# Tail of the expert phase: split load and evacuation of the last down-projection chunk, and one combined guard around the rarely needed work

A Trainium2 kernel in Tile, reviewed for correctness before it was run.

## The reference

~~~python
import math
import jax, jax.numpy as jnp
from jax import lax
import numpy as np
D_MODEL = 2048
BATCH = 1
SEQ = 256
DEPTH = 1
MLA_HEADS = 8
MLA_NOPE = 128
MLA_ROPE = 64
MLA_QK = MLA_NOPE + MLA_ROPE
MLA_V = 128
Q_LORA = 512
KV_LORA = 256
ROPE_THETA = 10000.0
Q_BLOCK = 128
ML_HEADS = 8
ML_DQK = 128
ML_DV = 128
ML_CONV = 4
ML_CHUNK = 64
F_BIAS_LO = 3.0
F_BIAS_HI = 6.0
MLA_W = MLA_HEADS * MLA_V
ML_W = ML_HEADS * ML_DV
N_GROUPS = 4
EXP_PER_GROUP = 8
N_EXPERTS = N_GROUPS * EXP_PER_GROUP
TOP_K = 2
D_FF_EXPERT = 512
EPS = 1e-6
IN_SIZES = (Q_LORA, KV_LORA, MLA_ROPE, 2 * ML_HEADS * ML_DQK, ML_HEADS * ML_DV, ML_W, ML_HEADS, ML_HEADS, D_MODEL, D_MODEL)
IN_COLS = Q_LORA + KV_LORA + MLA_ROPE + 2 * ML_HEADS * ML_DQK + ML_HEADS * ML_DV + ML_W + 2 * ML_HEADS + 2 * D_MODEL
kernel_name = "hybrid_mla_mlstm_hmoe_adaln"
def rmsnorm(x, g):
    xf = x.astype(jnp.float32)
    xf = xf * lax.rsqrt(jnp.mean(xf * xf, axis=-1, keepdims=True) + EPS)
    return (xf * g.astype(jnp.float32)).astype(x.dtype)
def rope_tables(positions):
    inv = ROPE_THETA ** (-jnp.arange(0, MLA_ROPE, 2, dtype=jnp.float32) / MLA_ROPE)
    ang = positions.astype(jnp.float32)[..., None] * inv
    return jnp.cos(ang), jnp.sin(ang)
def apply_rope(t, cos, sin):
    cos = cos[:, :, None, :].astype(t.dtype)
    sin = sin[:, :, None, :].astype(t.dtype)
    t1, t2 = jnp.split(t, 2, axis=-1)
    return jnp.concatenate([t1 * cos - t2 * sin, t1 * sin + t2 * cos], axis=-1)
def causal_conv(u, w, b):
    C = u.shape[-1]
    out = lax.conv_general_dilated(u, w[:, None, :].astype(u.dtype), window_strides=(1,), padding=((ML_CONV - 1, 0),), dimension_numbers=('NWC', 'WIO', 'NWC'), feature_group_count=C)
    return out + b.astype(u.dtype)
def mla_attention(cq, ckv, kpe, cos, sin, q_a_norm_g, w_uq, kv_a_norm_g, w_ukv, q_norm_g, k_norm_g):
    B, S, _ = cq.shape
    q = (rmsnorm(cq, q_a_norm_g) @ w_uq).reshape(B, S, MLA_HEADS, MLA_QK)
    kv = (rmsnorm(ckv, kv_a_norm_g) @ w_ukv).reshape(B, S, MLA_HEADS, MLA_NOPE + MLA_V)
    k_nope, v = kv[..., :MLA_NOPE], kv[..., MLA_NOPE:]
    k = jnp.concatenate([k_nope, jnp.broadcast_to(kpe[:, :, None, :], (B, S, MLA_HEADS, MLA_ROPE))], axis=-1)
    q = rmsnorm(q, q_norm_g)
    k = rmsnorm(k, k_norm_g)
    q = jnp.concatenate([q[..., :MLA_NOPE], apply_rope(q[..., MLA_NOPE:], cos, sin)], axis=-1)
    k = jnp.concatenate([k[..., :MLA_NOPE], apply_rope(k[..., MLA_NOPE:], cos, sin)], axis=-1)
    nb = S // Q_BLOCK
    q_blocks = q.reshape(B, nb, Q_BLOCK, MLA_HEADS, MLA_QK).transpose(1, 0, 2, 3, 4)
    key_pos = jnp.arange(S)
    scale = MLA_QK ** -0.5
    def attend(args):
        q_blk, blk = args
        s = jnp.einsum('bqhd,bkhd->bhqk', q_blk, k).astype(jnp.float32) * scale
        q_pos = blk * Q_BLOCK + jnp.arange(Q_BLOCK)
        s = jnp.where(key_pos[None, :] <= q_pos[:, None], s, -jnp.inf)
        p = jax.nn.softmax(s, axis=-1).astype(v.dtype)
        return jnp.einsum('bhqk,bkhd->bqhd', p, v)
    o = lax.map(attend, (q_blocks, jnp.arange(nb)))
    return o.transpose(1, 0, 2, 3, 4).reshape(B, S, MLA_W)
def mlstm_chunkwise(q, k, v, i_pre, f_pre):
    B, S, H, _ = q.shape
    nc = S // ML_CHUNK
    f32 = jnp.float32
    def chunks(t):
        return t.astype(f32).reshape(B, nc, ML_CHUNK, H, -1).transpose(1, 0, 3, 2, 4)
    def gate_chunks(t):
        return t.astype(f32).reshape(B, nc, ML_CHUNK, H).transpose(1, 0, 3, 2)
    qc = chunks(q)
    kc = chunks(k) * (ML_DQK ** -0.5)
    vc = chunks(v)
    log_i = gate_chunks(i_pre)
    b_cum = jnp.cumsum(gate_chunks(jax.nn.log_sigmoid(f_pre.astype(f32))), axis=-1)
    causal = jnp.tril(jnp.ones((ML_CHUNK, ML_CHUNK), dtype=bool))
    def step(carry, inp):
        C, n, m = carry
        q_, k_, v_, b_, li = inp
        log_w = jnp.where(causal, b_[..., :, None] - b_[..., None, :] + li[..., None, :], -jnp.inf)
        log_inter = b_ + m[..., None]
        m_t = jnp.maximum(jnp.max(log_w, axis=-1), log_inter)
        w = jnp.exp(log_w - m_t[..., None])
        a = jnp.exp(log_inter - m_t)
        s = jnp.einsum('bhtd,bhsd->bhts', q_, k_) * w
        num = jnp.einsum('bhts,bhse->bhte', s, v_) + a[..., None] * jnp.einsum('bhtd,bhde->bhte', q_, C)
        den = jnp.sum(s, axis=-1) + a * jnp.einsum('bhtd,bhd->bht', q_, n)
        h = num / jnp.maximum(jnp.abs(den), jnp.exp(-m_t))[..., None]
        b_last = b_[..., -1]
        log_g = b_last[..., None] - b_ + li
        m_new = jnp.maximum(b_last + m, jnp.max(log_g, axis=-1))
        g = jnp.exp(log_g - m_new[..., None])
        decay = jnp.exp(b_last + m - m_new)
        C = decay[..., None, None] * C + jnp.einsum('bhs,bhsd,bhse->bhde', g, k_, v_)
        n = decay[..., None] * n + jnp.einsum('bhs,bhsd->bhd', g, k_)
        return (C, n, m_new), h
    init = (jnp.zeros((B, H, ML_DQK, ML_DV), f32), jnp.zeros((B, H, ML_DQK), f32), jnp.zeros((B, H), f32))
    _, h = lax.scan(step, init, (qc, kc, vc, b_cum, log_i))
    return h.transpose(1, 0, 3, 2, 4).reshape(B, S, H, ML_DV).astype(v.dtype)
def hybrid_mixer(h, cos, sin, w_in, q_a_norm_g, w_uq, kv_a_norm_g, w_ukv, q_norm_g, k_norm_g, conv_w, conv_b, b_mlstm_gates, mlstm_norm_g, w_proj_a, w_proj_b, w_out):
    B, S, _ = h.shape
    proj = h @ w_in
    split_at = np.cumsum(IN_SIZES)[:-1].tolist()
    cq, ckv, kpe, ml_qk, ml_v, ml_o, ml_i, ml_f, g_a, g_b = jnp.split(proj, split_at, axis=-1)
    out_a = mla_attention(cq, ckv, kpe, cos, sin, q_a_norm_g, w_uq, kv_a_norm_g, w_ukv, q_norm_g, k_norm_g)
    qk = jax.nn.silu(causal_conv(ml_qk, conv_w, conv_b))
    ml_q, ml_k = jnp.split(qk, 2, axis=-1)
    ml_q = ml_q.reshape(B, S, ML_HEADS, ML_DQK)
    ml_k = ml_k.reshape(B, S, ML_HEADS, ML_DQK)
    ml_v = ml_v.reshape(B, S, ML_HEADS, ML_DV)
    i_pre = ml_i + b_mlstm_gates[0].astype(ml_i.dtype)
    f_pre = ml_f + b_mlstm_gates[1].astype(ml_f.dtype)
    hm = mlstm_chunkwise(ml_q, ml_k, ml_v, i_pre, f_pre)
    hm = rmsnorm(hm, mlstm_norm_g.reshape(ML_HEADS, ML_DV)).reshape(B, S, ML_W) * jax.nn.sigmoid(ml_o)
    mixed = jax.nn.sigmoid(g_a) * (out_a @ w_proj_a) + jax.nn.sigmoid(g_b) * (hm @ w_proj_b)
    return mixed @ w_out
def hier_moe(h, w_group, b_group, w_router, b_router, w_gate_e, w_up_e, w_down_e):
    B, S, D = h.shape
    t = h.reshape(B * S, D)
    T = t.shape[0]
    g_logits = (t @ w_group).astype(jnp.float32) + b_group.astype(jnp.float32)
    g_prob = jax.nn.softmax(g_logits, axis=-1)
    g_sel = jnp.argmax(g_logits, axis=-1)
    g_w = jnp.take_along_axis(g_prob, g_sel[:, None], axis=-1)[:, 0]
    e_logits = ((t @ w_router).astype(jnp.float32) + b_router.astype(jnp.float32)).reshape(T, N_GROUPS, EXP_PER_GROUP)
    e_in = jnp.take_along_axis(e_logits, g_sel[:, None, None], axis=1)[:, 0]
    top_p, top_i = lax.top_k(jax.nn.softmax(e_in, axis=-1), TOP_K)
    weights = g_w[:, None] * top_p / jnp.sum(top_p, axis=-1, keepdims=True)
    expert_idx = g_sel[:, None] * EXP_PER_GROUP + top_i
    comb = jnp.sum(jax.nn.one_hot(expert_idx, N_EXPERTS, dtype=jnp.float32) * weights[..., None], axis=1).astype(t.dtype)
    out = jnp.zeros_like(t)
    for gi in range(N_GROUPS):
        sl = slice(gi * EXP_PER_GROUP, (gi + 1) * EXP_PER_GROUP)
        hg = jnp.einsum('td,edf->tef', t, w_gate_e[sl])
        hu = jnp.einsum('td,edf->tef', t, w_up_e[sl])
        act = jax.nn.silu(hg) * hu * comb[:, sl, None]
        out = out + jnp.einsum('tef,efd->td', act, w_down_e[sl])
    return out.reshape(B, S, D)
def setup_inputs(seed: int = 0) -> dict:
    key = jax.random.key(seed)
    ks = jax.random.split(key, 32)
    L = DEPTH
    f32 = jnp.float32
    def nrm(k, shape, fan_in):
        return jax.random.normal(k, shape, f32) * (fan_in ** -0.5)
    def gain(k, shape):
        return 1.0 + 0.02 * jax.random.normal(k, shape, f32)
    def bias(k, shape, s=0.01):
        return s * jax.random.normal(k, shape, f32)
    f_bias = jnp.linspace(F_BIAS_LO, F_BIAS_HI, ML_HEADS, dtype=f32)
    b_mlstm_gates = jnp.stack([bias(ks[13], (L, ML_HEADS), 0.1), f_bias[None, :] + bias(ks[14], (L, ML_HEADS), 0.1)], axis=1)
    positions = jnp.arange(SEQ, dtype=jnp.int32)[None, :] + jax.random.randint(ks[2], (BATCH, 1), 0, 1024, dtype=jnp.int32)
    return {
        "x": jax.random.normal(ks[0], (BATCH, SEQ, D_MODEL), f32),
        "c": jax.random.normal(ks[1], (BATCH, D_MODEL), f32),
        "positions": positions,
        "w_ada": nrm(ks[3], (L, D_MODEL, 6 * D_MODEL), D_MODEL),
        "b_ada": bias(ks[4], (L, 6 * D_MODEL), 0.02),
        "norm_mix_g": gain(ks[5], (L, D_MODEL)),
        "w_in": nrm(ks[6], (L, D_MODEL, IN_COLS), D_MODEL),
        "q_a_norm_g": gain(ks[7], (L, Q_LORA)),
        "w_uq": nrm(ks[8], (L, Q_LORA, MLA_HEADS * MLA_QK), Q_LORA),
        "kv_a_norm_g": gain(ks[9], (L, KV_LORA)),
        "w_ukv": nrm(ks[10], (L, KV_LORA, MLA_HEADS * (MLA_NOPE + MLA_V)), KV_LORA),
        "q_norm_g": gain(ks[11], (L, MLA_QK)),
        "k_norm_g": gain(ks[12], (L, MLA_QK)),
        "conv_w": nrm(ks[15], (L, ML_CONV, 2 * ML_HEADS * ML_DQK), ML_CONV),
        "conv_b": bias(ks[16], (L, 2 * ML_HEADS * ML_DQK)),
        "b_mlstm_gates": b_mlstm_gates,
        "mlstm_norm_g": gain(ks[17], (L, ML_W)),
        "w_proj_a": nrm(ks[18], (L, MLA_W, D_MODEL), MLA_W),
        "w_proj_b": nrm(ks[19], (L, ML_W, D_MODEL), ML_W),
        "w_out": nrm(ks[20], (L, D_MODEL, D_MODEL), D_MODEL),
        "norm_ffn_g": gain(ks[21], (L, D_MODEL)),
        "w_group": nrm(ks[22], (L, D_MODEL, N_GROUPS), D_MODEL),
        "b_group": bias(ks[23], (L, N_GROUPS)),
        "w_router": nrm(ks[24], (L, D_MODEL, N_EXPERTS), D_MODEL),
        "b_router": bias(ks[25], (L, N_EXPERTS)),
        "w_gate_e": nrm(ks[26], (L, N_EXPERTS, D_MODEL, D_FF_EXPERT), D_MODEL),
        "w_up_e": nrm(ks[27], (L, N_EXPERTS, D_MODEL, D_FF_EXPERT), D_MODEL),
        "w_down_e": nrm(ks[28], (L, N_EXPERTS, D_FF_EXPERT, D_MODEL), D_FF_EXPERT),
    }
def reference(x, c, positions, w_ada, b_ada, norm_mix_g, w_in, q_a_norm_g, w_uq, kv_a_norm_g, w_ukv, q_norm_g, k_norm_g, conv_w, conv_b, b_mlstm_gates, mlstm_norm_g, w_proj_a, w_proj_b, w_out, norm_ffn_g, w_group, b_group, w_router, b_router, w_gate_e, w_up_e, w_down_e):
    cos, sin = rope_tables(positions)
    cond = jax.nn.silu(c)
    for l in range(DEPTH):
        mod = cond @ w_ada[l] + b_ada[l]
        sh_a, sc_a, gt_a, sh_m, sc_m, gt_m = [m[:, None, :] for m in jnp.split(mod, 6, axis=-1)]
        h = rmsnorm(x, norm_mix_g[l]) * (1.0 + sc_a) + sh_a
        x = x + gt_a * hybrid_mixer(h, cos, sin, w_in[l], q_a_norm_g[l], w_uq[l], kv_a_norm_g[l], w_ukv[l], q_norm_g[l], k_norm_g[l], conv_w[l], conv_b[l], b_mlstm_gates[l], mlstm_norm_g[l], w_proj_a[l], w_proj_b[l], w_out[l])
        h = rmsnorm(x, norm_ffn_g[l]) * (1.0 + sc_m) + sh_m
        x = x + gt_m * hier_moe(h, w_group[l], b_group[l], w_router[l], b_router[l], w_gate_e[l], w_up_e[l], w_down_e[l])
    return x
_drawn_inputs = setup_inputs
def setup_inputs(seed=0):
    import zlib
    import numpy as np
    out = dict(_drawn_inputs(seed))
    spreads = {}
    factors = {'q_a_norm_g': 8.0,
     'kv_a_norm_g': 8.0,
     'q_norm_g': 3.9,
     'k_norm_g': 8.0,
     'conv_b': 57.441,
     'mlstm_norm_g': 23.039,
     'b_group': 36.65,
     'norm_ffn_g': 3.729,
     'b_router': 8.0}
    for name, (base, spread) in spreads.items():
        noise = np.random.default_rng([zlib.crc32(name.encode()), seed]).standard_normal(out[name].shape)
        drawn = base * np.exp(spread * noise) if base else spread * noise
        out[name] = __import__('jax').numpy.asarray(drawn.astype(out[name].dtype))
    for name, factor in factors.items():
        out[name] = (out[name] * factor).astype(out[name].dtype)
    return out
~~~

## The kernel before

This version passed the check below.

Parts that the change does not touch are left out, as marked.

~~~python
from contextlib import ExitStack
import numpy as np
import concourse.bass as bass
import concourse.tile as tile
from concourse import mybir
from concourse._compat import with_exitstack
F32 = mybir.dt.float32
F32R = mybir.dt.float32r
I32 = mybir.dt.int32
U32 = mybir.dt.uint32
AF = mybir.ActivationFunctionType
ALU = mybir.AluOpType
AX = mybir.AxisListType
PSUM = bass.MemoryType.PSUM
P = 128
T = 256
D = 2048
KT = D // P
H = 8
EPS = 1e-6
NE = 32
NEG = -1.0e30
HEAD_QK = 4
A2_BUFS = 25
B2 = 10
SKIP = [0, 1]
BIG2 = 4
RING = 7
EARLY = (1, 1)
AHEAD2 = 6
AHEAD_B = 2
TURN0 = 0
FIRST = "prrrtrtrtrtr"
HTURN = [1, 1]
HEAVY_SHARE = 0.2
W4 = 3
AHEAD = 6
AH0 = 0
ADA_NUM = 2.9
ADA_DEN = 7
GATE_AHEAD = 8
ADA_SKIP = 12
HEAD_N = 7 + HEAD_QK
WHOLE = 8
# ... lines 45 to 50 left out
COLS, NCOLS = _slots(("b_ada", 96), ("mix_g", 16), ("qa_g", 4), ("kva_g", 2), ("qn_g", 1), ("qr_g", 1), ("kn_g", 1),
                     ("kr_g", 1), ("conv_w", 64), ("conv_b", 16), ("ml_g", 8), ("ffn_g", 16), ("gate_b", 16),
                     ("route_b", 36), ("inv", 1), ("cond", 16))
CONST, NCONST = _slots(("ident", 128), ("ustrict", 128), ("iota1", 128), ("giota", 32), ("eiota", 32),
                       ("ltmask", 32), ("static", 32), ("ecol", 1), ("scol", 1))
MASKS, NMASKS = _slots(("causal", 128), ("mask_st", 384), ("upper", 256), ("rot", 128), ("dup", 128), ("sel8", 64), ("sel2", 8))
DENSE = 0
HEAVY = [("dense", 0)]
LIGHT = [("stack", 1, 2)] + [("stack", r, 4) for r in (3, 7, 11, 15, 19, 23)]
LAST = ("stack", 27, 4)
@with_exitstack
def decoder_layer_kernel(ctx, tc, xT, c, pos, cols_d, const_d, mask_d, w_ada, w_head, w_half, w_blk, w_mlv, w_pa, w_pb, w_out,
# ... lines 63 to 66 left out
    keep = ctx.enter_context(tc.tile_pool(name="keep", bufs=1))
    psum = ctx.enter_context(tc.tile_pool(name="psum", bufs=8, space=PSUM))
    big = ctx.enter_context(tc.tile_pool(name="big", bufs=9))
    w4 = ctx.enter_context(tc.tile_pool(name="w4", bufs=W4))
    gx = ctx.enter_context(tc.tile_pool(name="gx", bufs=8))
    def bank(name):
        return psum.tile([P, 512], F32, name=name, tag="bank")
    def u8(name, dt=F32):
        return big.tile([P, 2048], dt, name=name, tag="u8")
    def w8(name, dt=F32):
        return w4.tile([P, 2048], dt, name=name, tag="w8")
# ... lines 78 to 81 left out
    xs = keep.tile([P, KT, T], F32, name="xs")
    cols = keep.tile([P, NCOLS], F32, name="cols")
    const = keep.tile([P, NCONST], F32, name="const")
    mod = keep.tile([P, 96], F32, name="mod")
    gs = keep.tile([P, 2, KT], F32, name="gs")
    bada1 = keep.tile([P, 96], F32, name="bada1")
    epsc = keep.tile([P, 1], F32, name="epsc")
    ones = keep.tile([P, P], F32, name="ones")
    rstd2 = keep.tile([P, T], F32, name="rstd2")
    warm = keep.tile([P, 1], F32, name="warm")
    lcol = keep.tile([36, 1], F32, name="lcol")
    lg = keep.tile([P, 2, 40], F32, name="lg")
# ... lines 94 to 119 left out
    def ada_bias(a, b):
        vec.tensor_tensor(mod[:, a:b], mod[:, a:b], col("b_ada", a, b - a), op=ALU.add)
    def ada_gain(which, k0, k1, base, g):
        s = slice(base + k0, base + k1)
        if k1 - k0 == 1:
# ... lines 125 to 132 left out
    a1 = phase_a.enter_context(tc.tile_pool(name="a1", bufs=1))
    a2 = phase_a.enter_context(tc.tile_pool(name="a2", bufs=A2_BUFS))
    masks = a1.tile([P, NMASKS], F32, name="masks")
# ... lines 136 to 138 left out
    def t2(name, dt=F32):
        return a2.tile([P, 512], dt, name=name, tag="t2")
    def tx(name, which, dt=F32):
        return gx.tile([P, 516], dt, name=name, tag=which)
    def pairx(name, which, dt=F32):
        return by2(tx(name, which, dt)[:, :512])
    def pair(name, dt=F32):
# ... lines 146 to 155 left out
    def split_act(src, name, make=None):
# ... lines 157 to 159 left out
        return hi, lo
    def mm3(out, wh, wl, xh, xl, first, last):
        pe.matmul(out, wh, xh, start=first, stop=False)
        pe.matmul(out, wh, xl, start=False, stop=False)
# ... lines 164 to 285 left out
    def rope_tables():
        pi = a2.tile([P, T], I32, name="pi", tag="t2")
# ... lines 288 to 363 left out
    SC = 192.0 ** -0.5
    sel2 = a1.tile([40, 8], F32R, name="sel2")
    def sel(h):
        return sel2[:, h:h + 1].to_broadcast([40, P])
    def split_rows(src):
        n = src.shape[-1]
        r = a2.tile([40, 512], F32R, name="hl", tag="t2")[:, :n]
# ... lines 371 to 373 left out
        return r
    def head_stat(which, pr, sq, extra):
        for h in range(2):
            p0 = 64 * h
# ... lines 378 to 396 left out
    def q_gemm():
        for ch in (2, 0, 1):
            raw = load(w_uq[ch])
            for half in range(2):
                b = bank("qb")
                def fn(wh, wl, b=b):
                    for j in range(2):
                        for k in range(4):
                            s = slice(j * 512 + k * P, j * 512 + (k + 1) * P)
                            xh, xl = cn[k // 2]
                            mm3(b[:, j * T:(j + 1) * T], wh[:, s], wl[:, s], xh[:, k % 2], xl[:, k % 2], k == 0, k == 3)
                def after(b=b, ch=ch, half=half):
                    s = square(b)
                    if ch == 2:
# ... lines 411 to 428 left out
    rq = a1.tile([P, 2, 8], F32, name="rq")
    def qk_scale():
        rqf = rq.rearrange("p a h -> p (a h)")
        act.activation(rqf, stat["q"][:, 0:16], AF.Sqrt, bias=epsc, scale=1.0 / 192)
        row = a2.tile([8, T], F32, name="rrow", tag="t2")
# ... lines 434 to 494 left out
    def softmax(s, h0, nh, w, tt):
        sv = s.rearrange("p (h w) -> p h w", w=w)
        mx = a1.tile([P, 8], F32, name="mx", bufs=4)
# ... lines 498 to 556 left out
    def ml_gates():
        li = a1.tile([P, 2, 8], F32, name="li")
        lf = a1.tile([P, 6, 16], F32, name="lf")
# ... lines 560 to 596 left out
        acol = a1.tile([P, 2, 8], F32, name="acol")
        vec.tensor_tensor(acol, cb[:, 0:16].rearrange("p (a h) -> p a h", h=8), li, op=ALU.add)
        sc = [a2.tile([8, 384], F32, name=f"sc{i}", tag="t2") for i in range(2)]
# ... lines 600 to 606 left out
        m = a2.tile([8, 384], F32, name="mrow", tag="t2")
        vec.tensor_copy(m[:, 0:T], sc[i][:, P:])
        vec.tensor_copy(m[:, T:], sc[i][:, T:384])
        em = a2.tile([8, T], F32, name="em", tag="t2")
# ... lines 611 to 619 left out
    def ml_heads():
# ... lines 621 to 647 left out
        dn = a2.tile([8, T], F32, name="dn", tag="t2")
# ... lines 649 to 688 left out
    for k in range(KT):
# ... lines 690 to 715 left out
        for j0, j1 in ((0, 6), (6, HEAD_N)):
            def fn(wh, wl, j0=j0, j1=j1, k=k):
                for j in range(j0, j1):
                    s = slice((j - j0) * P, (j - j0 + 1) * P)
                    mm3(hblk[j], wh[:, s], wl[:, s], hhk(k), hlk(k), k == 0 and j % 2 == 0,
                        k == KT - 1 and (j % 2 == 1 or j == HEAD_N - 1))
            push(raw[:, j0 * P:j1 * P], fn, after_head if k == KT - 1 and j1 == HEAD_N else None)
        while n_first < 14 * (k - 7) // 8:
            next(firsts)
            n_first += 1
    for _ in firsts:
        pass
    for i in range(6):
        half_pair(w_half[i], 1, add_part(("qk", i), then=lambda i=i: side.append(conv_pair(i))))
        if i == 3:
            q_gemm()
# ... lines 732 to 744 left out
    def gate(i):
        store, pr = (mixed, i) if i < 8 else (gated, i - 8)
        def after(b):
            store[pr] = t2("mx")
            act.activation(store[pr], b, AF.Sigmoid)
        pair_gemm([w_blk[2 * i + j] for j in range(2)], "ga", after)
    def proj(i):
# ... lines 752 to 763 left out
    for i in range(16 + GATE_AHEAD):
        if i < 16:
            gate(i)
        if i >= GATE_AHEAD:
            proj(i - GATE_AHEAD)
    def slab(e, w, ch):
        return w[bass.ds(e, 1), ch].rearrange("a p k -> p (a k)")
    def expert_slab(r, w, ch):
        return slab(expert(r), w, ch)
    def load_expert(e, w, ch):
        if isinstance(e, int):
            n = ch + (0 if w is w_gu else 8)
            return ahead[n] if n < len(ahead) else fetch(w[e, ch])
        return fetch(slab(e, w, ch))
    def ahead1(gen):
        prev = None
        for item in gen:
            if prev is not None:
                yield prev
            prev = item
        yield prev
    def dense(e, sel_w, weights, xh, xl):
        W = T + 2
        def gu(u):
            for ch in range(4):
                raw = load_expert(e(), w_gu, 4 * u + ch)
                for a in range(2):
                    yield 4 * ch + 2 * a, split(raw[:, a * 1024:(a + 1) * 1024])
        for u in range(2):
            gb = [bank("gu") for _ in range(4)]
            for k0, (wh, wl) in ahead1(gu(u)):
                for k in (k0, k0 + 1):
                    for f in range(4):
                        s = slice((k - k0) * 512 + f * P, (k - k0) * 512 + (f + 1) * P)
                        mm3(gb[f][:, :W], wh[:, s], wl[:, s], xh[k // 2][:, k % 2, :W], xl[k // 2][:, k % 2, :W],
                            k == 0, k == KT - 1)
                yield 0.5
            if u == 0:
                at = [s2("at") for _ in range(2)]
                bias = mo.tile([P, 8], F32, name="bias", bufs=2)
            else:
                cw = bank("cw")
                pe.matmul(cw[:, :T], sel_w(), weights(), start=True, stop=True)
                wt = s2("wt")
                act.activation(wt[:, :T], cw[:, :T], AF.Copy)
            for f in range(4):
                g, dst = gb[f][:, :T], at[f // 2][:, (f % 2) * T:(f % 2 + 1) * T]
                bc = bias[:, 4 * u + f:4 * u + f + 1]
                y = wt[:, T:] if u else dst
                act.activation(bc, gb[f][:, T:T + 1], AF.Copy)
                vec.tensor_tensor(y, g, rstd2, op=ALU.mult)
                if u == 0:
# ... lines 816 to 819 left out
        for f2 in range(2):
            t = at[f2]
            th, tl = s2("ath", F32R), s2("atl", F32R)
            act.activation(th, t, AF.Copy)
            vec.tensor_tensor(tl, t, th.bitcast(F32), op=ALU.subtract)
            at[f2] = (th, tl)
        yield "act"
        def dn():
            for ch in range(4):
                raw = load_expert(e(), w_dn, ch)
                for a in range(2):
                    yield 2 * ch + a, split(raw[:, a * 1024:(a + 1) * 1024])
        for n, (wh, wl) in ahead1(dn()):
            if n % 2 == 0:
                bs = [bank("dd") for _ in range(2)]
            for d in range(4):
                o = bs[d // 2][:, (d % 2) * T:(d % 2 + 1) * T]
                for j in range(2):
                    f = (n % 2) * 2 + j
                    s = slice(j * 512 + d * P, j * 512 + (d + 1) * P)
                    fs = slice(j * T, (j + 1) * T)
                    mm3(o, wh[:, s], wl[:, s], at[n % 2][0][:, fs], at[n % 2][1][:, fs], f == 0 and d % 2 == 0,
                        f == 3 and d % 2 == 1)
            if n % 2:
                for d in range(4):
# ... lines 845 to 848 left out
    wr = a1.tile([P, KT * 36], F32, name="wr")
    nc.scalar.dma_start(wr, w_rt)
    accs = t2("accs")
    lb = bank("lb")
    last = {}
    ahead = []
    def prefetch(how=load):
        n = len(ahead)
        ahead.append(how(w_gu[DENSE, n] if n < 8 else w_dn[DENSE, n - 8]))
    xgh, xgl = [], []
    def split_ffn(n, x, xg):
        vec.tensor_scalar(xg[:, :T], x[:, :T], gs[:, 1, n:n + 1], None, op0=ALU.mult)
        pool.tensor_copy(xg[:, T:T + 2], mod[:, 48 + n:49 + n].to_broadcast([P, 2]))
        if n % 2 == 0:
            xgh.append(tx("xgh", "txh", F32R).rearrange("p (k t) -> p k t", t=T + 2))
            xgl.append(tx("xgl", "txl", F32R).rearrange("p (k t) -> p k t", t=T + 2))
        hi, lo = [x[-1][:, n % 2, :T + 2] for x in (xgh, xgl)]
        act.activation(hi, xg[:, :T + 2], AF.Copy)
        vec.tensor_tensor(lo, xg[:, :T + 2], hi.bitcast(F32), op=ALU.subtract)
    def logit(n, xg):
        yield
        pe.matmul(lb[:36, :T + 1], wr[:, n * 36:(n + 1) * 36], xg[:, :T + 1], start=n == 0, stop=n == KT - 1)
    for n in range(KT):
        b = bank("wo")
        def after(b=b, n=n):
            vec.scalar_tensor_tensor(xs[:, n], b[:, :T], mod[:, 32 + n:33 + n], xs[:, n], op0=ALU.mult, op1=ALU.add)
            sq = t2("sq") if n else accs
            act.activation(sq[:, :T], xs[:, n], AF.Square)
            if 0 < n < KT - 1:
                pool.tensor_tensor(accs[:, :T], accs[:, :T], sq[:, :T], op=ALU.add)
            xg = t2("xg")
            split_ffn(n, xs[:, n], xg)
            last[0] = sq
            side.append(logit(n, xg))
            if n == KT - 4:
                tc.keep_in_program_order(act.activation(warm, epsc, AF.Ln))
        push_block(load(w_out[n]), b[:, :T], KT, pick(mxs, 0), pick(mxs, 1), after)
        if n >= KT - AHEAD + AH0:
            prefetch()
    flush()
    first = dense(lambda: DENSE, lambda: con("ident", DENSE, DENSE + 1, p1=32).to_broadcast([32, P]),
                  lambda: R["qT"][:, 1], xgh, xgl)
    while rest_ada:
        tick()
# ... lines 893 to 898 left out
    pe.matmul(sb2[:, :T], ones, accs[:, :T], start=True, stop=False)
    pe.matmul(sb2[:, :T], ones, last[0][:, :T], start=False, stop=True)
    rsqrt(rstd2, sb2[:, :T], D)
    while side:
        step()
    for _ in range(EARLY[1]):
        started += next(first)
    act.activation(lcol, lb[:36, T:T + 1], AF.Copy)
    lsb = t2("lsb")[:36, :T]
    vec.tensor_tensor(lsb, lb[:36, :T], rstd2[:36], op=ALU.mult)
    vec.tensor_scalar(lsb, lsb, lcol, None, op0=ALU.add)
    tb = bank("tb")
    for tt in range(2):
        for i, x in ((0, lsb), (2, rstd2[:36])):
            pe.transpose(tb[:, (i + tt) * P:(i + tt) * P + 36], x[:, tt * P:(tt + 1) * P], con("ident", 0, 36, p1=36))
    phase_a.close()
    mo = ctx.enter_context(tc.tile_pool(name="mo", bufs=1, reuse_waits="tile"))
    big2 = ctx.enter_context(tc.tile_pool(name="big2", bufs=BIG2, reuse_waits="tile"))
    b2 = ctx.enter_context(tc.tile_pool(name="b2", bufs=B2, reuse_waits="tile"))
    def s2(name, dt=F32):
        return b2.tile([P, 512], dt, name=name, tag="t2b")
    def v8(name, dt=F32):
        return big2.tile([P, 2048], dt, name=name, tag="u8b")
    turn = [TURN0] + HTURN
    def fetch(src):
        turn[0] += 1
        raw = v8("rawb") if (turn[0] * turn[1]) // turn[2] > ((turn[0] - 1) * turn[1]) // turn[2] else u8("raw")
        nc.sync.dma_start(raw, src)
        return raw
    ring = []
    room = [u8] * RING
    def fetch_used(src, rank):
        if room:
            ring.append(room.pop(0)("ring"))
            nc.sync.dma_start(ring[-1], src)
            return ring[-1]
        ring.append(ring.pop(0))
        nc.sync.dma_start(ring[-1], src, cond=used(rank))
        return ring[-1]
    def small(name, shape, dt=F32):
        return mo.tile(shape, dt, name=name)
    xr = [v8("xr") for _ in range(2)]
    for _ in range(AHEAD_B):
        prefetch(fetch)
    def x1_rows():
        for q in range(4):
            rb = [bank("rb") for _ in range(2)]
            for tt in range(2):
                for i in range(4):
                    pe.transpose(rb[tt][:, i * P:(i + 1) * P], xs[:, 4 * q + i, tt * P:(tt + 1) * P], ident)
            s = slice(q * 512, (q + 1) * 512)
            keep = tc.keep_in_program_order if pinned else lambda x: x
            keep(act.activation(xr[0][:, s], rb[0], AF.Copy))
            keep(vec.tensor_copy(xr[1][:, s], rb[1]))
            yield
    R = {}
    def router():
        tv = tb[:, 0:T].rearrange("p (a c) -> p a c", c=P)
        rb = col("route_b", 0, 36)
        vec.tensor_tensor(lg[:, :, 0:4], tv[:, :, 0:4], rb[:, None, 0:4].to_broadcast([P, 2, 4]), op=ALU.add)
        vec.tensor_tensor(lg[:, :, 8:40], tv[:, :, 4:36], rb[:, None, 4:36].to_broadcast([P, 2, 32]), op=ALU.add)
        rcol = small("rcol", [P, 2])
        act.activation(rcol, tb[:, T:].rearrange("p (a c) -> p a c", c=P)[:, :, 0], AF.Copy)
        R["rcol"] = rcol
        work = s2("work")
        parts, n = [], 0
        for shape in ((2, 2, 32), (2, 32), (2, 32), (2, 32), (2, 2, 8), (2, 2, 8), (2, 8), (2, 8)):
            w = int(np.prod(shape))
            pat = "p (a b c) -> p a b c" if len(shape) == 3 else "p (a b) -> p a b"
            parts.append(work[:, n:n + w].rearrange(pat, **dict(zip("abc", shape))))
            n += w
        oh, A, cb, lm, m8, f8, sc, ex = parts
        i8 = small("i8", [P, 2, 2, 8], U32)
        for tt in range(2):
            vec.max(m8[:, 0, tt], lg[:, tt, 0:8])
# ... lines 974 to 987 left out
        nb = bank("nb")
        for tt in range(2):
            pe.matmul(nb[:32, 0:32], ones[:, 0:32], A[:, tt], start=tt == 0, stop=tt == 1)
        for tt in range(2):
            pe.matmul(nb[:32, 32:33], A[:, tt], ones[:, 0:1], start=tt == 0, stop=tt == 1)
        cnt = small("cnt", [32, 33])
        rk = small("rk", [32, 64])
        rank = small("rank", [32, 1])
        perm = small("perm", [32, 32])
        vec.tensor_tensor(cnt[:, 0:32], nb[:32, 0:32], con("static", p1=32), op=ALU.add)
        vec.tensor_tensor(cnt[:, 32:33], nb[:32, 32:33], con("scol", p1=32), op=ALU.add)
        vec.scalar_tensor_tensor(rk[:, 0:32], cnt[:, 0:32], cnt[:, 32:33], con("ltmask", p1=32), op0=ALU.is_equal, op1=ALU.mult)
        vec.scalar_tensor_tensor(rk[:, 32:64], cnt[:, 0:32], cnt[:, 32:33], rk[:, 0:32], op0=ALU.is_gt, op1=ALU.add,
                                 accum_out=rank)
        vec.tensor_scalar(perm, con("eiota", p1=32), rank, None, op0=ALU.is_equal)
        yield
        ob = bank("ob")
        pe.matmul(ob[0:1, 0:32], con("ecol", p1=32), perm, start=True, stop=False)
        pe.matmul(ob[0:1, 32:64], cnt[:, 32:33], perm, start=False, stop=True)
        order = small("order", [1, 64], I32)
        vec.tensor_copy(order, ob[0:1, 0:64])
        R["order"] = order
        yield
        vec.tensor_scalar(sc[:, :, 0:1], m8[:, 0, :, 0:1], -1.0, None, op0=ALU.mult)
        for tt in range(2):
            act.activation(ex[:, tt], lg[:, tt, 0:8], AF.Exp, bias=sc[:, tt, 0:1], accum_out=sc[:, tt, 1:2])
        vec.reciprocal(sc[:, :, 1:2], sc[:, :, 1:2])
        vec.tensor_tensor(sc[:, :, 2:3], m8[:, 1, :, 1:2], m8[:, 1, :, 0:1], op=ALU.subtract)
        act.activation(sc[:, :, 3:4], sc[:, :, 2:3], AF.Exp)
        vec.tensor_scalar(sc[:, :, 4:5], sc[:, :, 3:4], 1.0, None, op0=ALU.add)
        vec.reciprocal(sc[:, :, 4:5], sc[:, :, 4:5])
        vec.tensor_tensor(sc[:, :, 5:6], sc[:, :, 1:2], sc[:, :, 4:5], op=ALU.mult)
        vec.tensor_tensor(sc[:, :, 6:7], sc[:, :, 5:6], sc[:, :, 3:4], op=ALU.mult)
        for tt in range(2):
            vec.tensor_scalar(cb[:, tt], oh[:, 0, tt], sc[:, tt, 5:6], None, op0=ALU.mult)
            vec.scalar_tensor_tensor(cb[:, tt], oh[:, 1, tt], sc[:, tt, 6:7], cb[:, tt], op0=ALU.mult, op1=ALU.add)
        pb = bank("pb")
        us = con("ustrict")
        pe.matmul(pb[:, 0:32], us, A[:, 0], start=True, stop=True)
        pe.matmul(pb[:, 32:64], ones, A[:, 0], start=True, stop=False)
        pe.matmul(pb[:, 32:64], us, A[:, 1], start=False, stop=True)
        qp = small("qp", [P, 2, 2, 32])
        vec.scalar_tensor_tensor(qp[:, 0], pb[:, 0:64].rearrange("p (a e) -> p a e", e=32), 1.0, A, op0=ALU.add, op1=ALU.mult)
        vec.tensor_copy(qp[:, 1], cb)
        yield
        qT = small("qT", [32, 2, T])
        qb = bank("qb")
        for j in range(2):
            for tt in range(2):
                pe.transpose(qb[:32, j * T + tt * P:j * T + (tt + 1) * P], qp[:, j, tt], ident)
        act.activation(flat(qT), qb[:32], AF.Copy)
        yield
        qs = small("qs", [P, 2, 2, 32])
        sb = bank("sb")
        for j in range(2):
            for tt in range(2):
                o = (j * 2 + tt) * 32
                pe.matmul(sb[:, o:o + 32], qT[:, j, tt * P:(tt + 1) * P], perm, start=True, stop=True)
        vec.tensor_copy(qs, sb[:, 0:128].rearrange("p (j a e) -> p j a e", j=2, a=2))
        R.update(qs=qs, qT=qT, perm=perm)
        yield
        over = small("over", [32, 4])
        permo = small("permo", [32, 32])
        cap = over[:, 0:1]
        vec.tensor_scalar(cap, rank, 3.0, 32.0, op0=ALU.is_lt, op1=ALU.mult)
        vec.tensor_scalar(over[:, 1:2], rank, 1.0, 192.0, op0=ALU.is_lt, op1=ALU.mult)
        vec.scalar_tensor_tensor(cap, cap, 32.0, over[:, 1:2], op0=ALU.add, op1=ALU.add)
        vec.tensor_tensor(over[:, 2:3], cnt[:, 32:33], cap, op=ALU.is_gt)
        vec.scalar_tensor_tensor(qT[:, 0], qT[:, 0], cap, qT[:, 1], op0=ALU.is_gt, op1=ALU.mult)
        lb2 = bank("lb2")
        pe.matmul(lb2[:32, 64:65], con("ustrict", 0, 32, p1=32), over[:, 2:3], start=True, stop=True)
        vec.tensor_copy(over[:, 3:4], lb2[:32, 64:65])
        vec.tensor_scalar(permo, con("eiota", p1=32), over[:, 3:4], over[:, 2:3], op0=ALU.is_equal, op1=ALU.mult)
        lb3 = bank("lb3")
        pe.matmul(lb3[0:1, 0:32], con("ecol", p1=32), permo, start=True, stop=False)
        pe.matmul(lb3[0:1, 32:33], over[:, 2:3], ones[:32, 0:1], start=False, stop=True)
        spill = small("spill", [1, 33], I32)
        vec.tensor_copy(spill, lb3[0:1, 0:33])
        R.update(spill=spill, permo=permo)
        yield
    reg = {}
    def expert(r):
        if r not in reg:
            reg[r] = nc.sync.value_load(R["order"][0:1, r:r + 1], min_val=0, max_val=NE - 1)
        return reg[r]
    routed = {}
    def used(r):
        if r not in routed:
            routed[r] = nc.sync.value_load(R["order"][0:1, 32 + r:33 + r], min_val=0, max_val=2 * T) != 0
        return routed[r]
    def store(i):
        nc.sync.dma_start(outT[:, 4 * i:4 * i + 4], xs[:, 4 * i:4 * i + 4])
    def accumulate(d, src):
        vec.scalar_tensor_tensor(xs[:, d], src, mod[:, 80 + d:81 + d], xs[:, d], op0=ALU.mult, op1=ALU.add)
    def prep(r0, E):
        C = P // E
        qs = R["qs"]
        G = s2("G")
        gt = [G[:, tt * P:(tt + 1) * P] for tt in range(2)]
        gw = [G[:, T + tt * P:T + (tt + 1) * P] for tt in range(2)]
        for tt in range(2):
            g3 = gt[tt].rearrange("p (e s) -> p e s", e=E)
            vec.tensor_tensor(g3, qs[:, 0, tt, r0:r0 + E, None].to_broadcast([P, E, C]),
                              con("iota1", 0, C)[:, None, :].to_broadcast([P, E, C]), op=ALU.is_equal)
            vec.tensor_tensor(gw[tt].rearrange("p (e s) -> p e s", e=E), g3,
                              qs[:, 1, tt, r0:r0 + E, None].to_broadcast([P, E, C]), op=ALU.mult)
            vec.tensor_scalar(gt[tt], gt[tt], R["rcol"][:, tt:tt + 1], None, op0=ALU.mult)
        cb = bank("cb")
        for tt in range(2):
            pe.transpose(cb[:, tt * P:(tt + 1) * P], gw[tt], ident)
        gT = s2("gT", F32R)
        wc = mo.tile([P, 1], F32, name="wc", bufs=3)
        vec.tensor_reduce(wc, cb[:, :T], axis=AX.X, op=ALU.add)
        vec.tensor_scalar(gT[:, :T], cb[:, :T], 0.0, None, op0=ALU.is_gt)
        xg = u8("xg")
        for q in range(4):
            b = bank("xb")
            for i in range(4):
                k = 4 * q + i
                for tt in range(2):
                    pe.matmul(b[:, i * P:(i + 1) * P], xr[tt][:, k * P:(k + 1) * P], gt[tt], start=tt == 0, stop=tt == 1)
            dst = xg[:, q * 512:(q + 1) * 512]
            for i in range(4):
                k, ks = 4 * q + i, slice(i * P, (i + 1) * P)
                if i % 2:
                    vec.tensor_scalar(dst[:, ks], b[:, ks], gs[:, 1, k:k + 1], mod[:, 48 + k:49 + k], op0=ALU.mult, op1=ALU.add)
                else:
                    act.activation(dst[:, ks], b[:, ks], AF.Identity, bias=mod[:, 48 + k:49 + k], scale=gs[:, 1, k:k + 1])
        return xg, gT, wc
    pre = {}
    def together(calls):
        head = calls[-1]()
        with tc.issue_after(head.ins):
            for call in calls[:-1]:
                call()
    def stack(r0, E, last):
        C = P // E
        xg, gT, wc = pre[r0]
        ranks = range(r0, r0 + E)
        gu = [bank("gu") for _ in range(2)]
        def packed(out, x, k, ws, cut, first, stop):
            def one(j):
                return lambda: pe.matmul(out[j * C:(j + 1) * C, :], x[:, k * P + j * C:k * P + (j + 1) * C], ws[j][:, cut],
                                         start=first, stop=stop)
            return [one(j) for j in range(E)]
        for m in range(8):
            ch = 4 * (m % 2) + m // 2
            u, k0 = ch // 4, 4 * (ch % 4)
            ws = [fetch_used(expert_slab(n, w_gu, ch), n) for n in ranks]
            calls = []
            for i in range(4):
                k = k0 + i
                calls.append(packed(gu[u], xg, k, ws, slice(i * 512, (i + 1) * 512), k == 0, k == KT - 1))
            together(calls[0])
            for group in calls[1:]:
                for call in group:
                    call()
            yield E
        s = s2("s")
        act.activation(s, gu[0], AF.Silu)
        vec.scalar_tensor_tensor(s, gu[1], wc, s, op0=ALU.mult, op1=ALU.mult)
        yield "act"
        ab = bank("ab")
        for f in range(4):
            pe.transpose(ab[:, f * P:(f + 1) * P], s[:, f * P:(f + 1) * P], ident)
        aT = s2("aT")
        act.activation(aT, ab, AF.Copy)
        def finish(ch, yb):
            yh, yl = s2("yh", F32R), s2("yl", F32R)
            act.activation(yh, yb, AF.Copy)
            vec.tensor_tensor(yl, yb, yh.bitcast(F32), op=ALU.subtract)
            return ch, yh, yl
        def combine(ch, yh, yl):
            for pr in range(2):
                ob = bank("ob")
                for i in range(2):
                    ds_ = slice((2 * pr + i) * P, (2 * pr + i + 1) * P)
                    o = ob[:, i * T:(i + 1) * T]
                    pe.matmul(o, yh[:, ds_], gT[:, :T], start=True, stop=False)
                    pe.matmul(o, yl[:, ds_], gT[:, :T], start=False, stop=True)
                for i in range(2):
                    accumulate(4 * ch + 2 * pr + i, ob[:, i * T:(i + 1) * T])
        done = None
        for ch in range(4):
            ws = [fetch_used(expert_slab(n, w_dn, ch), n) for n in ranks]
            yb = bank("yb")
            calls = [packed(yb, aT, f, ws, slice(f * 512, (f + 1) * 512), f == 0, f == 3) for f in range(4)]
            together(calls[0])
            for group in calls[1:]:
                for call in group:
                    call()
            if done:
                combine(*done)
            done = finish(ch, yb)
            if last and ch == 3:
                assert streams[0] is None
                for i in range(3):
                    store(i)
            yield E
        combine(*done)
        if last:
            store(3)
    route, tiles = router(), x1_rows()
    for what in FIRST:
        if what == "p":
            pinned.append(1)
        elif what == "f":
            started += next(first)
        else:
            next(route if what == "r" else tiles, None)
    for _ in (*route, *tiles):
        pass
    pinned.clear()
    def unit(u):
        if u[0] == "dense":
            r = u[1]
            return dense(lambda: expert(r), lambda: R["perm"][:, r:r + 1].to_broadcast([32, P]), lambda: R["qT"][:, 1], xgh, xgl)
        return stack(u[1], u[2], u is LIGHT[-1])
    def stream(units, gen=None):
        ready = lambda u: u[0] == "dense" or u[1] in pre
        for i in range(-1 if gen else 0, len(units)):
            if i >= 0:
                if not ready(units[i]):
                    pre[units[i][1]] = prep(*units[i][1:])
                gen = unit(units[i])
            for what in gen:
                if what != "act":
                    yield what
                else:
                    if i + 1 < len(units) and not ready(units[i + 1]):
                        pre[units[i + 1][1]] = prep(*units[i + 1][1:])
                    yield "act"
    heavy, light = stream(HEAVY, first), stream(LIGHT)
    n_light = 12.0 * sum(u[2] for u in LIGHT)
    n_heavy = HEAVY_SHARE * n_light
    streams, total, done = [heavy, light], (n_heavy, n_light), [started, 0.0]
    forced, later = [], [v8] * 2 + [w8] * W4
    while any(streams):
        i = forced.pop(0) if forced else int(done[0] / total[0] > done[1] / total[1])
        if not streams[i]:
            i = 1 - i
        got = next(streams[i], None)
        if got == "act":
            forced = [1 - i] * SKIP[i]
        elif got:
            done[i] += got
            if not streams[0] and later:
                room.append(later.pop(0))
        else:
            streams[i] = None
    with tc.If(nc.values_load(R["order"][0:1, 32 + LAST[1]:33 + LAST[1]], min_val=0, max_val=2 * T) != 0):
        for _ in stream([LAST]):
            pass
        for k in range(4):
            store(k)
    n_spill = nc.values_load(R["spill"][0:1, 32:33], min_val=0, max_val=NE - 1)
    with tc.For_i(0, n_spill, 1) as i:
        e = nc.sync.value_load(R["spill"][0:1, bass.ds(i, 1)], min_val=0, max_val=NE - 1)
        which = s2("which")[:32, :P]
        vec.tensor_copy(which, R["permo"][:, bass.ds(i, 1)].to_broadcast([32, P]))
        del xgh[:], xgl[:]
        for k in range(KT):
            tb = bank("tb")
            for tt in range(2):
                pe.transpose(tb[:, tt * P:(tt + 1) * P], xr[tt][:, k * P:(k + 1) * P], ident)
            xg = s2("xg")
            split_ffn(k, tb, xg)
        for _ in dense(lambda: e, lambda: which, lambda: R["qT"][:, 0], xgh, xgl):
            pass
        for k in range(4):
            store(k)
_TWO_PI = 2.0 * np.pi
C1 = 6.28125
C2 = float(np.float32(np.floor((_TWO_PI - C1) * 2.0 ** 21) / 2.0 ** 21))
C3 = float(np.float32(_TWO_PI - C1 - C2))
def _constants():
    k = np.zeros((P, NCONST), np.float32)
    m = np.zeros((P, NMASKS), np.float32)
    def put(name, a):
        a = np.asarray(a, np.float32)
        dst, where = (k, CONST) if name in CONST else (m, MASKS)
        dst[:a.shape[0], where[name]] = a
    i = np.arange(P)
    tri = (i[:, None] <= i[None, :]).astype(np.float32)
    caus = np.where(i[None, :] <= i[:, None], 0.0, NEG)
    put("ident", np.eye(P))
    put("causal", caus)
    put("mask_st", np.concatenate([caus.T, np.zeros((P, P)), caus.T], 1))
    put("upper", np.concatenate([tri, np.ones((P, P))], 1))
    put("ustrict", i[:, None] < i[None, :])
    rot = np.zeros((P, P))
    for b in (0, 64):
# ... lines 1280 to 1285 left out
    put("sel8", np.tile(np.eye(8).reshape(1, 64), (P, 1)))
    put("iota1", np.tile(i + 1, (P, 1)))
    e = np.arange(NE)
    put("giota", np.tile(e // 8, (P, 1)))
    put("eiota", np.tile(e, (P, 1)))
    put("ltmask", e[None, :] < e[:, None])
    st = np.where(e == DENSE, -1.0e6, 0.0)
    put("static", np.tile(st, (NE, 1)))
# ... lines 1294 to 1296 left out
def _layout(v):
    f = lambda n: np.asarray(v[n])
    pk = lambda w: np.ascontiguousarray(w.reshape(-1, P, w.shape[-1]).transpose(1, 0, 2))
    vc = lambda a: a.reshape(-1, P).T
    def blocks(w, nb=1):
        k, n = w.shape
# ... lines 1303 to 1308 left out
    gap = np.zeros((D, 24), w_in.dtype)
    head = np.concatenate([cq, ckv, kpe, mi, gap, mf, gap, mqk[:, :P * HEAD_QK]], 1).reshape(KT, P, HEAD_N * P)
    two = np.concatenate([mqk[:, P * HEAD_QK:], mlo], 1)
    half = np.stack([blocks(two[:D // 2], 2), blocks(two[D // 2:], 2)], 1)
# ... lines 1313 to 1321 left out
    gu = np.concatenate([f("w_gate_e")[0], f("w_up_e")[0]], 2)
    gu = gu.reshape(NE, 4, 4, P, 2, 512).transpose(0, 4, 1, 3, 2, 5).reshape(NE, 8, P, 2048)
    dn = f("w_down_e")[0].reshape(NE, 4, P, 4, 512).transpose(0, 3, 2, 1, 4).reshape(NE, 4, P, 2048)
    const, masks = _constants()
    cols = np.zeros((P, NCOLS), np.float32)
# ... lines 1327 to 1343 left out
    put("inv", np.tile(inv, 4)[:, None])
    return {
# ... lines 1346 to 1360 left out
        "w_ukv": ukv,
        "w_rt": wr.reshape(P, KT * 36),
        "w_gu": gu,
        "w_dn": dn,
    }
def kernel(**inputs):
    import concourse.bacc as _bacc
    from concourse.bass_utils import run_bass_kernel_spmd as _run
    nc = _bacc.Bacc("TRN2", target_bir_lowering=False, num_devices=1)
    arrays, args = {}, []
    for name, a in _layout(inputs).items():
        a = np.ascontiguousarray(a)
        arrays[f"in_{name}_dram"] = a
        args.append(nc.dram_tensor(f"in_{name}_dram", a.shape, mybir.dt.from_np(a.dtype), kind="ExternalInput").ap())
    args.append(nc.dram_tensor("out_0_dram", (P, KT, T), F32, kind="ExternalOutput").ap())
    with tile.TileContext(nc) as tc:
        decoder_layer_kernel(tc, *args)
    r = _run(nc, [arrays], core_ids=[0])
# ... lines 1379 to 1381 left out
~~~

## The change

The change shortens the end of the kernel. For the last chunk of the last unconditional expert stack, each down-projection slab arrives in two conditional DMAs, so three quarters of the matmuls and the previous chunk's combine can run before the final quarter lands; the result is then evacuated in two halves. The test for the optional last stack and the spill loop are put under one outer branch, driven by a new word that adds the rank-27 token count to the number of spilled experts. When both are zero, one load and one branch skip everything.

~~~diff
--- before.py
+++ after.py
@@ -926,15 +926,16 @@
         nc.sync.dma_start(raw, src)
         return raw
     ring = []
     room = [u8] * RING
-    def fetch_used(src, rank):
+    def fetch_used(src, rank, cut=None):
         if room:
             ring.append(room.pop(0)("ring"))
             nc.sync.dma_start(ring[-1], src)
             return ring[-1]
         ring.append(ring.pop(0))
-        nc.sync.dma_start(ring[-1], src, cond=used(rank))
+        s = slice(0, cut)
+        nc.sync.dma_start(ring[-1][:, s], src[:, s], cond=used(rank))
         return ring[-1]
     def small(name, shape, dt=F32):
         return mo.tile(shape, dt, name=name)
     xr = [v8("xr") for _ in range(2)]
@@ -1005,8 +1006,10 @@
         pe.matmul(ob[0:1, 0:32], con("ecol", p1=32), perm, start=True, stop=False)
         pe.matmul(ob[0:1, 32:64], cnt[:, 32:33], perm, start=False, stop=True)
         order = small("order", [1, 64], I32)
         vec.tensor_copy(order, ob[0:1, 0:64])
+        rest = small("rest", [1, 1])
+        vec.tensor_copy(rest, ob[0:1, 32 + LAST[1]:33 + LAST[1]])
         R["order"] = order
         yield
         vec.tensor_scalar(sc[:, :, 0:1], m8[:, 0, :, 0:1], -1.0, None, op0=ALU.mult)
         for tt in range(2):
@@ -1060,10 +1063,11 @@
         vec.tensor_scalar(permo, con("eiota", p1=32), over[:, 3:4], over[:, 2:3], op0=ALU.is_equal, op1=ALU.mult)
         lb3 = bank("lb3")
         pe.matmul(lb3[0:1, 0:32], con("ecol", p1=32), permo, start=True, stop=False)
         pe.matmul(lb3[0:1, 32:33], over[:, 2:3], ones[:32, 0:1], start=False, stop=True)
-        spill = small("spill", [1, 33], I32)
-        vec.tensor_copy(spill, lb3[0:1, 0:33])
+        spill = small("spill", [1, 34], I32)
+        vec.tensor_copy(spill[:, 0:33], lb3[0:1, 0:33])
+        vec.tensor_tensor(spill[:, 33:34], lb3[0:1, 32:33], rest, op=ALU.add)
         R.update(spill=spill, permo=permo)
         yield
     reg = {}
     def expert(r):
@@ -1151,12 +1155,14 @@
         for f in range(4):
             pe.transpose(ab[:, f * P:(f + 1) * P], s[:, f * P:(f + 1) * P], ident)
         aT = s2("aT")
         act.activation(aT, ab, AF.Copy)
-        def finish(ch, yb):
+        def finish(ch, yb, parts=1):
             yh, yl = s2("yh", F32R), s2("yl", F32R)
-            act.activation(yh, yb, AF.Copy)
-            vec.tensor_tensor(yl, yb, yh.bitcast(F32), op=ALU.subtract)
+            for i in range(parts):
+                s = slice(i * 512 // parts, (i + 1) * 512 // parts)
+                act.activation(yh[:, s], yb[:, s], AF.Copy)
+                vec.tensor_tensor(yl[:, s], yb[:, s], yh[:, s].bitcast(F32), op=ALU.subtract)
             return ch, yh, yl
         def combine(ch, yh, yl):
             for pr in range(2):
                 ob = bank("ob")
@@ -1168,19 +1174,30 @@
                 for i in range(2):
                     accumulate(4 * ch + 2 * pr + i, ob[:, i * T:(i + 1) * T])
         done = None
         for ch in range(4):
-            ws = [fetch_used(expert_slab(n, w_dn, ch), n) for n in ranks]
+            final = last and ch == 3
+            assert not (final and room)
+            ws = [fetch_used(expert_slab(n, w_dn, ch), n, 3 * 512 if final else None) for n in ranks]
             yb = bank("yb")
             calls = [packed(yb, aT, f, ws, slice(f * 512, (f + 1) * 512), f == 0, f == 3) for f in range(4)]
             together(calls[0])
-            for group in calls[1:]:
+            for group in calls[1:3]:
                 for call in group:
+                    call()
+            if final:
+                for n, slot in zip(ranks, ws):
+                    nc.sync.dma_start(slot[:, 3 * 512:], expert_slab(n, w_dn, ch)[:, 3 * 512:], cond=used(n))
+                combine(*done)
+                done = None
+                together(calls[3])
+            else:
+                for call in calls[3]:
                     call()
             if done:
                 combine(*done)
-            done = finish(ch, yb)
-            if last and ch == 3:
+            done = finish(ch, yb, 2 if final else 1)
+            if final:
                 assert streams[0] is None
                 for i in range(3):
                     store(i)
             yield E
@@ -1234,29 +1251,30 @@
             if not streams[0] and later:
                 room.append(later.pop(0))
         else:
             streams[i] = None
-    with tc.If(nc.values_load(R["order"][0:1, 32 + LAST[1]:33 + LAST[1]], min_val=0, max_val=2 * T) != 0):
-        for _ in stream([LAST]):
-            pass
-        for k in range(4):
-            store(k)
-    n_spill = nc.values_load(R["spill"][0:1, 32:33], min_val=0, max_val=NE - 1)
-    with tc.For_i(0, n_spill, 1) as i:
-        e = nc.sync.value_load(R["spill"][0:1, bass.ds(i, 1)], min_val=0, max_val=NE - 1)
-        which = s2("which")[:32, :P]
-        vec.tensor_copy(which, R["permo"][:, bass.ds(i, 1)].to_broadcast([32, P]))
-        del xgh[:], xgl[:]
-        for k in range(KT):
-            tb = bank("tb")
-            for tt in range(2):
-                pe.transpose(tb[:, tt * P:(tt + 1) * P], xr[tt][:, k * P:(k + 1) * P], ident)
-            xg = s2("xg")
-            split_ffn(k, tb, xg)
-        for _ in dense(lambda: e, lambda: which, lambda: R["qT"][:, 0], xgh, xgl):
-            pass
-        for k in range(4):
-            store(k)
+    with tc.If(nc.values_load(R["spill"][0:1, 33:34], min_val=0, max_val=2 * T + NE) != 0):
+        with tc.If(nc.values_load(R["order"][0:1, 32 + LAST[1]:33 + LAST[1]], min_val=0, max_val=2 * T) != 0):
+            for _ in stream([LAST]):
+                pass
+            for k in range(4):
+                store(k)
+        n_spill = nc.values_load(R["spill"][0:1, 32:33], min_val=0, max_val=NE - 1)
+        with tc.For_i(0, n_spill, 1) as i:
+            e = nc.sync.value_load(R["spill"][0:1, bass.ds(i, 1)], min_val=0, max_val=NE - 1)
+            which = s2("which")[:32, :P]
+            vec.tensor_copy(which, R["permo"][:, bass.ds(i, 1)].to_broadcast([32, P]))
+            del xgh[:], xgl[:]
+            for k in range(KT):
+                tb = bank("tb")
+                for tt in range(2):
+                    pe.transpose(tb[:, tt * P:(tt + 1) * P], xr[tt][:, k * P:(k + 1) * P], ident)
+                xg = s2("xg")
+                split_ffn(k, tb, xg)
+            for _ in dense(lambda: e, lambda: which, lambda: R["qT"][:, 0], xgh, xgl):
+                pass
+            for k in range(4):
+                store(k)
 _TWO_PI = 2.0 * np.pi
 C1 = 6.28125
 C2 = float(np.float32(np.floor((_TWO_PI - C1) * 2.0 ** 21) / 2.0 ** 21))
 C3 = float(np.float32(_TWO_PI - C1 - C2))
~~~

## The check

The check is the build for the chip, then a run in the instruction-level simulator with its race detector on. The run must end, and the outputs must be finite and agree with the reference within bounds. The ways it can end:

A. it passes
B. a data race: two accesses to the same memory (SBUF, PSUM or DRAM) that nothing orders, a PSUM bank conflict among them
C. a semaphore race: a wait that different increments can meet, or an increment or clear that is not ordered with a wait and can change what the wait sees
D. deadlock or hang: instructions wait on each other for ever, whether the build finds the cycle, the simulator stops, or the run times out
E. NaN or inf turns up in an output or on the way
F. wrong values: finite, but they differ from the reference by more than the check allows
G. a read of memory that was never written or still holds another tile's data, or an access out of bounds
H. the build refuses the kernel: no space, an operand or instruction that the hardware rules do not allow, or a check of the builder such as low-precision accumulation
I. the chip stops the program with an error

## The review, before the run

**Split slab load.** `fetch_used(..., 3 * 512 if final else None)` writes columns 0..1535, and the later DMA writes `slot[:, 3 * 512:]`. Matmul groups f = 0, 1, 2 read 0..1535, and f = 3 reads 1536..2047. The `w_dn` layout stores four f segments of 512 per partition, so the cut falls on a segment boundary. Both DMAs use the same `used(n)` and the same cached expert register, so an unrouted rank leaves the slot wholly stale, as before. With `cut=None`, `slice(0, None)` is the whole row.

**Could the whole-slab branch take the cut call?** If `room` were non-empty, the room branch would ignore `cut`. `assert not (final and room)` guards this. The ring starts with 7 slots and gains 5 more, one per yield after the heavy stream ends. `n_heavy` is 0.2 × 12 × 26 = 62.4 against 312 for light, so two dense units of roughly 12 each finish near 120 of 312. All five extra slots are consumed long before the last chunk.

**Ordering on the ring.** Twelve slots at four per chunk means a slot was last read three chunks earlier. Dependencies follow the access ranges. Even if they were kept per whole tile, the second DMA would wait only on groups 0..2, which need only the first DMA. No cycle appears.

**PSUM accumulation.** With E = 4, C = 32, each expert writes its own 32-partition quadrant of `yb`. The Trainium skill's PSUM page makes the cleared zero region bank × quadrant, so issuing expert 3 first in `together(calls[3])` is harmless. Start and stop remain f = 0 and f = 3.

**Combine order.** In the final chunk, `combine(*done)` for chunk 2 runs before group 3, then `done = None` prevents a second add. Chunk 3 is combined after the loop. `store(0..2)` covers d = 0..11, all accumulated by then. `yb` plus two `ob` banks is the same bank demand as before.

**Two-part finish.** The halves are 0:256 and 256:512. ScalarE on the second half and VectorE on the first share a bank, but earlier accepted code has the same pattern (`prep` alternates both engines on `b`), and the scheduler serialises it. The local `s` in `finish` does not disturb the outer `s`.

**New guard word.** `rest` copies `ob` column 59, the rank-27 count. `static` carries −1e6 for the statically handled expert; the `scol` line is not shown, but the rank scheme needs the same shift there. That expert then has rank 31, so column 59 is non-negative. The sum is at most 512 + 32, matching `max_val=2 * T + NE`. Counts are sorted descending, so zero at rank 27 means ranks 28..30 are empty too. `tensor_tensor` has one PSUM and one SBUF operand, and its integer output is exact at this size.

**Space.** `rest` adds one small padded slot, and `spill` grows from 132 to 136 bytes. A rough sum of the visible pools leaves about 1 KiB per partition, so a refusal is unlikely.

**Least trusted: the loop inside the outer branch.** `turn = [0, 1, 1]` makes every `fetch` in the spill loop take `v8`. That pool has 4 slots: 2 hold `xr`, 2 hold ring tiles. The 3 `w8` slots also belong to the ring. Ring tiles are created outside the branches and last read inside the inner `If`. Previously they could be released between two top-level constructs. Now their release must be possible inside the outer `If`, before the loop body is given slots. If releases were held until the outer branch closes, the loop would have no `v8` slot and the build would report a slot deadlock. Slots are fixed at build time, so a release after the last reader inside a conditional is feasible, but no visible line proves it. Nested control flow also needs builder support, including register loads inside the branch. At run time the skip path leaves already stored outputs intact.

The dataflow suspicions close on code; the nested release does not close completely.

A 68%, B 4%, C 4%, D 10%, E 1%, F 4%, G 2%, H 6%, I 1%

Forecast: A.

## The result

The version deadlocked.

~~~text
DeadlockException: Deadlock detected!
Tile rawb_12871 (needed by I-12700, BassTileLoopBlock from kernel.py::1262) is waiting for a slot of tag 'u8b' of pool 'big2' (bufs=4); all of that tag's slots are held by ring_10463, ring_10484, xr_7473, xr_7474.
If the tiles on a line above must be live at the same time, raise bufs= for their tag or give some of them another tag.
  line 1394, in kernel: with tile.TileContext(nc) as tc:
~~~

## The repair

A later version passed the same check. Against the failing version:

~~~diff
--- before.py
+++ after.py
@@ -920,22 +920,25 @@
     def v8(name, dt=F32):
         return big2.tile([P, 2048], dt, name=name, tag="u8b")
     turn = [TURN0] + HTURN
     def fetch(src):
         turn[0] += 1
         raw = v8("rawb") if (turn[0] * turn[1]) // turn[2] > ((turn[0] - 1) * turn[1]) // turn[2] else u8("raw")
         nc.sync.dma_start(raw, src)
         return raw
     ring = []
-    room = [u8] * RING
+    room, borrowed = [u8] * RING, []
     def fetch_used(src, rank, cut=None):
         if room:
-            ring.append(room.pop(0)("ring"))
+            make = room.pop(0)
+            ring.append(make("ring"))
+            if make is not u8:
+                borrowed.append(ring[-1])
             nc.sync.dma_start(ring[-1], src)
             return ring[-1]
         ring.append(ring.pop(0))
         s = slice(0, cut)
         nc.sync.dma_start(ring[-1][:, s], src[:, s], cond=used(rank))
         return ring[-1]
     def small(name, shape, dt=F32):
         return mo.tile(shape, dt, name=name)
     xr = [v8("xr") for _ in range(2)]
@@ -1246,18 +1249,19 @@
         got = next(streams[i], None)
         if got == "act":
             forced = [1 - i] * SKIP[i]
         elif got:
             done[i] += got
             if not streams[0] and later:
                 room.append(later.pop(0))
         else:
             streams[i] = None
+    ring[:] = [slot for slot in ring if not any(slot is b for b in borrowed)]
     with tc.If(nc.values_load(R["spill"][0:1, 33:34], min_val=0, max_val=2 * T + NE) != 0):
         with tc.If(nc.values_load(R["order"][0:1, 32 + LAST[1]:33 + LAST[1]], min_val=0, max_val=2 * T) != 0):
             for _ in stream([LAST]):
                 pass
             for k in range(4):
                 store(k)
         n_spill = nc.values_load(R["spill"][0:1, 32:33], min_val=0, max_val=NE - 1)
         with tc.For_i(0, n_spill, 1) as i:
             e = nc.sync.value_load(R["spill"][0:1, bass.ds(i, 1)], min_val=0, max_val=NE - 1)
~~~

## Which parts matter

Each of these was run through the same check:

- only the part of the repair at lines 929 to 932 (from `room = [u8] * RING`) of the failing version: deadlocked, as before

## Why

**The lines.** The fault comes from nesting the spill loop under the new outer branch while the last stack, in the same branch, still uses borrowed slots:

`with tc.If(nc.values_load(R["spill"][0:1, 33:34], ...) != 0):`

Line 1262 of the failing version, which the tool names, is `with tc.For_i(0, n_spill, 1) as i:`.

**Who holds the slots, in code order.** Pool `big2` has `BIG2 = 4` slots for tag `u8b`.

1. `xr = [v8("xr") for _ in range(2)]` takes two slots. The spill loop itself reads `xr` in its transposes, so these must stay live.
2. After the heavy stream ends, `room.append(later.pop(0))` hands out `later = [v8] * 2 + [w8] * W4`. The first two entries become ring tiles in `u8b`, which fills the pool.
3. Inside the outer branch comes `stream([LAST])`. With E = 4 it calls `fetch_used` 8 × 4 + 4 × 4 = 48 times. The ring has 7 + 5 = 12 tiles and rotates on every call, so each tile is used four more times, the two borrowed ones included.
4. Still inside the outer branch comes the loop. `turn = [TURN0] + HTURN` is [0, 1, 1], so the test in `fetch` is always true and every expert slab there asks for `v8("rawb")`.

**Who waits for whom.** The loop needs at least one `u8b` slot for `rawb`. All four are held by two `xr` and two `ring` tiles, exactly the list in the message.

A tile is released only after all its accessors, and a conditional block is scheduled as one unit. The ring tiles are accessed both outside the outer branch and inside it, so their release falls after that whole branch. The branch contains the loop, which waits for the release. In the earlier passing version the inner `If` and the loop were separate top-level blocks, so the release could fall between them.

**The repair.** The line that acts is

`ring[:] = [slot for slot in ring if not any(slot is b for b in borrowed)]`

It stands before the outer branch and leaves only the seven `u8` tiles for `LAST`. The borrowed tiles then have their last access before the branch, their release can precede it, and the loop finds two `u8b` slots.

The edits at `room` and in `fetch_used` only record which ring tiles did not come from `u8`. Run alone they deadlocked as before, which fits, since they change no access. The filter needs the name `borrowed`, so the two hunks belong together.

This cures the cycle and does not merely silence the report: the set of tiles used inside the branch changes. Its price is that `LAST` rotates over 7 slots where it had 12; the time cost is not shown.

**Not settled.** The message lists waiter and holders, not where the release was placed; that part is inferred from the nesting and from the repair. The repair also drops the three `w8` tiles. Whether keeping those would have blocked the loop is not run, and the body of `split` is left out. Undoing only the outer nesting in this version is also not run. The split slab load and the two-part `finish` stand unchanged in the version that passed, so neither prevents a pass.

## On a chip

Nothing reaches a chip: the deadlock over slots is raised while the kernel is built, when the `TileContext` at line 1394 does its scheduling, so no program exists to run. This rests on the tool message and the code.

## The review in hindsight

The review found the place and the cause but forecast A, giving D 10%. Under "Least trusted" it counted the four `v8` slots as two `xr` and two ring tiles, saw that every loop `fetch` takes `v8`, and wrote that "the loop would have no `v8` slot and the build would report a slot deadlock" if releases were held until the outer branch closes.

The step that went wrong is: "Slots are fixed at build time, so a release after the last reader inside a conditional is feasible, but no visible line proves it." It assumed a tile accessed both outside and inside a branch could be given back part-way through that branch, and then let the unproved step count towards passing.

The code supported the opposite reading. A conditional is scheduled as one discrete unit, and a release depends on all accessors. The ring tiles are created in the light stream, outside, and the 48 `fetch_used` calls of `LAST` touch all twelve of them inside. In the old version the point where they could be released in time for the loop was the gap between two top-level blocks, and the diff removed that gap. The review noted this too ("Previously they could be released between two top-level constructs"). With zero free slots counted, the nesting deserved the larger chance.

## What to carry to other kernels

When two blocks that stood one after the other are moved under a common branch, list the tiles accessed both outside it and in either block, and suppose that none of them is released until the branch closes. Then count the slots left for the tiles that the second block allocates. Here that count was 4 − 2 − 2 = 0. Ending the borrowed ring tiles' use before the branch restored the build, while bookkeeping that changed no access left the deadlock in place.
